# A change to a kernel

A Trainium2 kernel in Tile for eight cores. Each change is traced through the code before it is run; then its result is given, and at the end why.

## The inputs

From the reference program:

~~~python
D_MODEL = 1024
BATCH = 1
SEQ = 4096
DEPTH = 1
HEAD_DIM = 64
MIX_WIDTH = D_MODEL
ATTN_WIDTH = MIX_WIDTH // 2
ATTN_Q_HEADS = ATTN_WIDTH // HEAD_DIM
ATTN_KV_HEADS = 2
KV_WIDTH = ATTN_KV_HEADS * HEAD_DIM
WINDOW = 128
ATTN_BLOCK = 128
RWKV_WIDTH = MIX_WIDTH // 4
RWKV_HEADS = RWKV_WIDTH // HEAD_DIM
DECAY_LORA = 64
ICLR_LORA = 64
RWKV_LN_EPS = 64e-5
GLA_VAL_WIDTH = MIX_WIDTH // 4
GLA_HEADS = 4
GLA_VAL_DIM = GLA_VAL_WIDTH // GLA_HEADS
GLA_KEY_WIDTH = GLA_VAL_WIDTH // 2
GLA_KEY_DIM = GLA_KEY_WIDTH // GLA_HEADS
GLA_GATE_LORA = 16
GLA_GATE_NORMALIZER = 16.0
GLA_CHUNK = 64
IN_SPLITS = (ATTN_WIDTH, KV_WIDTH, KV_WIDTH, ATTN_WIDTH,
             3 * RWKV_WIDTH, RWKV_WIDTH,
             GLA_KEY_WIDTH, GLA_KEY_WIDTH, GLA_VAL_WIDTH, GLA_VAL_WIDTH)
IN_WIDTH = 2 * ATTN_WIDTH + 2 * KV_WIDTH + 4 * RWKV_WIDTH + 2 * GLA_KEY_WIDTH + 2 * GLA_VAL_WIDTH
NORM_EPS = 1e-6
kernel_name = "hybrid_swa_rwkv7_gla_parallel_heads"
~~~

The reference program's inputs, by name, type and shape, before any split over the cores:

~~~text
x: bfloat16 [1, 4096, 1024]
c: bfloat16 [1, 1024]
ada_w: bfloat16 [1, 1024, 3072]
ada_b: bfloat16 [1, 3072]
norm_pre: bfloat16 [1, 1024]
norm_post: bfloat16 [1, 1024]
w_in: bfloat16 [1, 1024, 3072]
w_out: bfloat16 [1, 1024, 1024]
attn_sinks: bfloat16 [1, 8]
rwkv_mu_rkv: bfloat16 [1, 768]
rwkv_mu_w: bfloat16 [1, 1024]
rwkv_mu_a: bfloat16 [1, 1024]
rwkv_w0: bfloat16 [1, 256]
rwkv_w1: bfloat16 [1, 1024, 64]
rwkv_w2: bfloat16 [1, 64, 256]
rwkv_a0: bfloat16 [1, 256]
rwkv_a1: bfloat16 [1, 1024, 64]
rwkv_a2: bfloat16 [1, 64, 256]
rwkv_k_k: bfloat16 [1, 256]
rwkv_k_a: bfloat16 [1, 256]
rwkv_r_k: bfloat16 [1, 4, 64]
rwkv_ln_w: bfloat16 [1, 256]
rwkv_ln_b: bfloat16 [1, 256]
gla_gk1: bfloat16 [1, 1024, 16]
gla_gk2: bfloat16 [1, 16, 128]
gla_gk_b: bfloat16 [1, 128]
gla_norm_w: bfloat16 [1, 64]
~~~

## The kernel

This version passes the check below. Parts that the changes do not touch are left out, as marked.

~~~python
import numpy as np
import ml_dtypes
from concourse import mybir, bass
from concourse.libnrt import (
    PhysicalAddress,
    get_dma_mask_from_physical,
    logical_to_physical_core_id,
)
BF = mybir.dt.bfloat16
F32 = mybir.dt.float32
U16 = mybir.dt.uint16
A = mybir.AluOpType
# ... lines 13 to 19 left out
def _constants():
    t = np.arange(128)
    ident = np.eye(128)
    blk = (t[:, None] // 64 == t[None, :] // 64).astype(np.float64)
    center = ident - blk / 64.0
# ... lines 25 to 28 left out
    strict = (t64 < s64).astype(np.float64)
    ident2 = (t64 == s64).astype(np.float64)
    gram = np.concatenate([strict_t, incl_t] * 4, axis=1)
# ... lines 32 to 34 left out
    parts = dict(
        ident=ident,
        half_ident=0.5 * ident,
        blk=blk,
        half_blk=0.5 * blk,
        mean_blk=blk / 64.0,
        center=center,
        gram=gram,
        strict=strict,
        ident2=ident2,
# ... lines 45 to 51 left out
    return np.concatenate(list(parts.values()), axis=1).astype(NP_BF), offs
# ... lines 53 to 73 left out
def _per_core():
    tab = np.zeros((8, 128, 12), np.float32)
# ... lines 76 to 80 left out
def kernel(tc, ins, outs, dbg=None):
# ... lines 82 to 93 left out
    V, S, P, PE = nc.vector, nc.scalar, nc.gpsimd, nc.tensor
# ... lines 95 to 99 left out
    ):
        S.preload_act_table_set("natural_log_exp_and_others")
        def bank(tag):
            return gr.tile([128, 512], F32, name=tag, tag=tag, bufs=2 if tag[0] == "p" else 1)
        rot = [0]
        def lane():
            rot[0] = (rot[0] + 1) % 4
            return bank(f"l{rot[0]}")
        def after(later, earlier):
            tc.add_manual_dep(later.ins, earlier.ins.name, mybir.DependencyInfo(mybir.DependencyClass.NoSync, mybir.DependencyReason.DATA), reason="table order")
        share = {
            "sga0": "eplus0", "sga1": "eplus1", "sga2": "alpha0", "sga3": "alpha1", "A1G": "rrk",
# ... lines 112 to 114 left out
        def sb(shape, dt, name, pool=ap):
            return pool.tile(shape, dt, name=name, tag=share.get(name, name))
        rows_a = sb([19, 128], BF, "rows_a")
        S.dma_start(out=rows_a[0:8, :], in_=ins["c"][0].rearrange("(r p) -> r p", p=128))
        S.dma_start(out=rows_a[8:16, :], in_=ins["norm_pre"][0].rearrange("(r p) -> r p", p=128))
        S.dma_start(out=rows_a[16:19, :], in_=ins["ada_b"][0].rearrange("(r p) -> r p", p=128))
        cst = sb([128, cst_np.shape[1]], BF, "cst")
        def C(name):
            o, n = offs[name]
            return cst[:, o : o + n]
# ... lines 125 to 127 left out
        for lo, hi in ((1280, 2048), (2304, 2816), (0, 768), (2048, 2304), (2816, 3072), (768, 1280)):
            W[lo, hi] = arena[:, apos : apos + 8 * (hi - lo)].rearrange("p (k n) -> p k n", k=8)
            apos += 8 * (hi - lo)
        def win(k, col, n):
            for (lo, hi), t in W.items():
                if lo <= col and col + n <= hi:
                    return t[:, k, col - lo : col - lo + n]
        xn = arena[:, 24576:29696].rearrange("p (i d) -> p i d", d=1024)
        TK = arena[:, 0:4096].rearrange("p (a i n) -> p a i n", a=2, i=4)
        X = arena[:, 4096:6144].rearrange("p (a i e n) -> p a i e n", a=2, i=4, e=2)
        GS = arena[:, 24576:28672].rearrange("p (a i n) -> p a i n", a=2, i=4)
# ... lines 139 to 144 left out
        xall = sb([128, 8, 450], BF, "xall")
        xall_f = xall[:].rearrange("p r n -> p (r n)")
# ... lines 147 to 153 left out
        tab = sb([128, 12], F32, "tab")
        nc.sync.dma_start(out=tab[:], in_=tab_d[bass.ds(pid, 1), :, :].rearrange("a p n -> (a p) n"))
# ... lines 156 to 160 left out
        def load_rows(t, base, names, eng):
            pos = 0
            for nm, n in names:
                src = ins[nm][0]
                if nm == "rwkv_r_k":
# ... lines 166 to 175 left out
        load_rows(rows_b, 0, (("gla_gk_b", 1), ("rwkv_mu_w", 8), ("rwkv_mu_a", 8), ("rwkv_mu_rkv", 6)), nc.sync)
        w_src = ins["w_in"][0].rearrange("(k p) n -> p k n", p=128)
        def load_w(lo, hi, eng):
            for (a, b), t in W.items():
                if a <= lo and hi <= b:
                    return eng.dma_start(out=t[:, :, lo - a : hi - a], in_=w_src[:, :, lo:hi])
        gk1 = sb([128, 8, 16], BF, "gk1")
        w2a = sb([128, 2, 256], BF, "w2a")
        V.memset(w2a[:], 0.0)
        gk2 = sb([16, 128], BF, "gk2")
        k_aug = sb([69, 2, 640], BF, "k_aug")
# ... lines 187 to 194 stand in the diff
        P.memset(Pst[:, :, 0, :], 0.0)
        Mbd = sb([128, 2, 128], BF, "Mbd")
        P.memset(Mbd[:], 0.0)
        SinBD = sb([128, 2, 128], BF, "SinBD")
        P.memset(SinBD[:], 0.0)
        SgBD = sb([128, 256], BF, "SgBD")
        P.memset(SgBD[:], 0.0)
        ones_c = sb([128, 128], BF, "ones_c")
        V.memset(ones_c[:], 1.0)
        ps = lane()[:].bitcast(BF)
        PE.transpose(ps[:, 0:19], rows_a[:], C("ident")[0:19, 0:19])
# ... lines 206 to 208 left out
        S.activation(ce[:], pva[:, 0:8], AF.Exp, scale=-1.0)
# ... lines 210 to 213 left out
        ps = lane()
# ... lines 215 to 223 left out
        def load(*a_, **k_):
            d = Q.dma_start(*a_, **k_)
            after(d, gate_dma)
        after(load_w(1536, 1792, Q), gate_dma)
# ... lines 228 to 233 left out
        load_rows(
            rows_c, NR1,
            (
                ("rwkv_k_k", 2), ("rwkv_w0", 2), ("rwkv_a0", 2), ("rwkv_k_a", 2), ("rwkv_r_k", 2), ("rwkv_ln_w", 2),
# ... lines 238 to 243 left out
        for lo, hi in ((1280, 1536), (1792, 2048), (2304, 2816), (2048, 2304), (2816, 3072), (768, 1280), (0, 768)):
            after(load_w(lo, hi, Q), gate_dma)
# ... lines 246 to 255 left out
        V.scalar_tensor_tensor(mod[:], ada[:, 8:16], 1.0, pva[:, 8:16], A.add, A.mult)
# ... lines 257 to 260 left out
        hT = sb([128, 8, 640], BF, "hT")
        for lo, hi in ((0, 2), (2, 5)):
            for i in range(lo, hi):
                src = xt[:, i, :] if i < 4 else xh
                if i % 2 == 0:
                    S.activation(xn[:, i, :], src, AF.Square, accum_out=ssx[:, i : i + 1])
                else:
                    after(V.tensor_tensor_reduce(xn[:, i, :], src, src, 1.0, 0.0, A.mult, A.add, ssx[:, i : i + 1]), mine_inst)
            S.activation(rsx[:, lo:hi], ssx[:, lo:hi], AF.Ln, scale=1.0 / 1024, bias=eps6[:])
            S.activation(rsx[:, lo:hi], rsx[:, lo:hi], AF.Exp, scale=-0.5)
            for i in range(lo, hi):
                src = xt[:, i, :] if i < 4 else xh
                V.tensor_scalar_mul(xn[:, i, :], src, rsx[:, i : i + 1])
        for k in range(8):
            ps = (bank(("pA", "pB")[k // 2 % 2]) if k < 4 else bank(f"l{k - 4}"))[:].bitcast(BF)
            for i in range(5):
                o = 0 if i == 4 else 128 + 128 * i
                PE.transpose(ps[:, o : o + 128], xn[:, i, 128 * k : 128 * k + 128], C("ident"))
            if k % 2 == 0:
                V.tensor_scalar(hT[:, k, :], ps[:, 0:640], mod[:, k : k + 1], ada[:, k : k + 1], A.mult, A.add)
            else:
                S.activation(hT[:, k, :], ps[:, 0:640], AF.Identity, scale=mod[:, k : k + 1], bias=ada[:, k : k + 1])
        V.tensor_scalar_mul(hT[:, :, 127:128], hT[:, :, 127:128], tab[:, 0:1])
        ps = lane()[:].bitcast(BF)
        PE.transpose(ps[:, 0:NR1], rows_b[:], C("ident")[0:NR1, 0:NR1])
        pvb = sb([128, NR1 + NR2], F32, "pvb")
        V.tensor_copy(pvb[:, 0:NR1], ps[:, 0:NR1])
        ps = lane()[:].bitcast(BF)
        PE.transpose(ps[:, 0:NR2], rows_c[:], C("ident")[0:NR2, 0:NR2])
        V.tensor_copy(pvb[:, NR1 : NR1 + NR2], ps[:, 0:NR2])
        def par(nm, j=0):
            o, n = rb[nm]
            return pvb[:, o + j : o + j + 1]
        def parn(nm):
            o, n = rb[nm]
            return pvb[:, o : o + n]
        omu = sb([128, 6], F32, "omu")
        V.tensor_scalar(omu[:], parn("rwkv_mu_rkv"), -1.0, 1.0, A.mult, A.add)
        hw0 = sb([128, 4], F32, "hw0")
        V.tensor_scalar_mul(hw0[:, 0:2], parn("rwkv_w0"), 0.5)
# ... lines 301 to 306 stand in the diff
        hln = sb([128, 5], F32, "hln")
        V.tensor_scalar_mul(hln[:, 0:2], parn("rwkv_ln_w"), 0.5)
        V.tensor_scalar_mul(hln[:, 2:4], parn("rwkv_ln_b"), 0.5)
        V.tensor_scalar_mul(hln[:, 4:5], parn("gla_norm_w"), 0.5)
        ngkb = sb([128, 1], F32, "ngkb")
        V.tensor_scalar_mul(ngkb[:], parn("gla_gk_b"), -1.0)
        for u, nm in enumerate(("rwkv_mu_w", "rwkv_mu_a")):
            o, n = rb[nm]
            sl = slice(64 * u, 64 * u + 64)
            P.tensor_tensor(lora_s[:, :, sl], lora1[:, :, sl], pvb[:, o : o + n].unsqueeze(2).to_broadcast([128, 8, 64]), A.mult)
        lora_m = lora1
        P.tensor_tensor(lora_m, lora1, lora_s, A.subtract)
        def project(col, n=128, rhs_lo=128, rhs_n=512):
            ps = bank("pA")
# ... lines 321 to 383 stand in the diff
        for k in range(8):
            PE.matmul(ps[:], lora_s[:, k, :], hT[:, k, 127:639], start=False, stop=k == 7)
# ... lines 386 to 543 stand in the diff
                V.scalar_tensor_tensor(Pst[:, p, ch + 1, :], ps[:, 0:128], Dall[:, p, ch : ch + 1], DBp[:, p, ch, :], A.mult, A.add)
        GT, Yloc = [], []
        xchg = sb([128, 450], BF, "xchg")
        for p in range(2):
# ... lines 548 to 554 stand in the diff
        ps = project(2304)
        gq = sb([128, 512], BF, "gq")
        S.activation(gq[:], ps[:], AF.Copy, scale=float(32.0**-0.5))
        ps_k = project(2432)
        Vg = sb([128, 4, 256], BF, "Vg")
        for i in range(4):
            ps = bank("pB")
            for k in range(8):
                PE.matmul(ps[:, 0:256], hT[:, k, 128 + 128 * i : 256 + 128 * i], win(k, 2560, 256), start=k == 0, stop=k == 7)
            S.copy(Vg[:, i, :], ps[:, 0:256])
        gb = sb([128, 512], F32, "gb")
        V.tensor_scalar_mul(gnz[:], gnz[:], -1.0 / 16.0)
        V.tensor_tensor_scan(gb[:], ones_c[:, 0:1].to_broadcast([128, 512]), gnz[:], 0.0, A.mult, A.add)
        P.memset(Zq, 0.0)
        gb4 = gb[:].rearrange("p (i t) -> p i t", t=128)
        gd = wk.tile([128, 512], F32, name="gd", tag="fB")[:].rearrange("p (i t) -> p i t", t=128)
        V.tensor_tensor(gd, gb4, gb4[:, :, 63:64].to_broadcast([128, 4, 128]), A.subtract)
        V.tensor_scalar(gd, gd, 80.0, -80.0, A.min, A.max)
        gep = wk.tile([128, 512], BF, name="gep", tag="bC")
        gem = wk.tile([128, 512], BF, name="gem", tag="bB")
        gef = sb([128, 512], BF, "gef")
        S.activation(gep[:], gd.rearrange("p i t -> p (i t)"), AF.Exp)
        S.activation(gem[:], gd.rearrange("p i t -> p (i t)"), AF.Exp, scale=-1.0)
        S.activation(gef[:], gb[:], AF.Exp)
# ... lines 579 to 584 left out
        S.activation(gde[:], gdd[:], AF.Exp)
        gkt = sb([128, 512], BF, "gkt")
        V.tensor_mul(gkt[:], ps_k[:], gem[:])
        for h in range(4):
            hs_ = slice(32 * h, 32 * h + 32)
            eng = V if h % 2 == 0 else P
            eng.tensor_mul(Zq[hs_, :, h, :], gq[hs_, :].rearrange("p (i t) -> p i t", t=128), gep[hs_, :].rearrange("p (i t) -> p i t", t=128))
# ... lines 592 to 594 left out
        ps_t = bank("pB")
        for i in range(4):
            tok = slice(128 * i, 128 * i + 128)
            PE.matmul(ps_t[:, tok], gkt[:, tok], C("ident"), start=True, stop=True)
        S.copy(ktok[:].rearrange("p i t -> p (i t)"), ps_t[:])
        for i in range(4):
            tok = slice(128 * i, 128 * i + 128)
            ps = bank("pB")
            PE.matmul(ps[:], gkt[:, tok], Zq[:, i, :, :].rearrange("p h t -> p (h t)"), start=True, stop=True)
            V.tensor_tensor(Gat[:, i, :].rearrange("p (h t) -> p h t", h=4), ps[:].rearrange("p (h t) -> p h t", h=4), C("causal_t").unsqueeze(1).to_broadcast([128, 4, 128]), A.mult)
        Rst = sb([128, 5, 64], BF, "Rst")
        Rf = sb([128, 64], F32, "Rf")
        for i in range(4):
            ps = bank("pB")
# ... lines 609 to 613 left out
            else:
                V.tensor_tensor(Rf[:], ps[:, 0:64], Rf[:], A.add)
# ... lines 616 to 621 left out
        for u in range(2):
            ps = bank("pB")
# ... lines 624 to 631 left out
        with tc.collective(replica_groups=GROUPS, shared_outs=[xall[:]], sems=1) as cc:
            inc = cc.remote_dma_broadcast_einops(xall[:], xchg[:], remote_sem=cc.sems[0], repeat="R p f -> S p R f")
            cc.wait_inc(cc.sems[0], inc, acquire=[xall[:]])
        for p in range(2):
            gp = bank("l2")
            yp = bank("l3")
            for ch in range(8):
                for e in range(2):
                    es = slice(64 * e, 64 * e + 64)
# ... lines 641 to 649 left out
        def gate(col, name):
            ps = project(col)
            th = wk.tile([128, 512], BF, name="gth", tag="bA")
            tanh(th[:], ps[:], scale=0.5)
            o = wk.tile([128, 512], BF, name=name, tag="bC") if name[:3] == "sgr" else sb([128, 512], BF, name)
            V.scalar_tensor_tensor(o[:], th[:], 1.0, ps[:], A.add, A.mult)
# ... lines 656 to 659 left out
        for lo, n in ((0, 128), (128, 512)):
            ps = project(512, 128, lo, n)
            for g in range(2):
                V.tensor_copy(k_aug[0:64, g, lo : lo + n], ps[64 * g : 64 * g + 64, 0:n])
        Va = sb([128, 5, 128], BF, "Va")
        for i in range(5):
            ps = bank("pA")
            for k in range(8):
                PE.matmul(ps[:, 0:128], hT[:, k, 128 * i : 128 * i + 128], win(k, 640, 128), start=k == 0, stop=k == 7)
            V.tensor_copy(Va[:, i, :], ps[:, 0:128])
        def q_proj(g):
            ps = project(128 * g)
            for e in range(2):
                S.activation(q_aug[0:64, 2 * g + e, :], ps[64 * e : 64 * e + 64, :], AF.Copy, scale=0.125)
# ... lines 674 to 679 left out
        V.tensor_copy(sk[0:8, :], C("ident")[0:8, 0:8])
        V.tensor_tensor(sk[0:8, :], sk[0:8, :], pvb[0:8, o : o + 1].to_broadcast([8, 8]), A.mult)
        ps = bank("pA")
        PE.matmul(ps[:, 0:8], ones_c[:], sk[:], start=True, stop=True)
        V.tensor_copy(sinks[:], ps[:, 0:8])
        mixT = hT[:].rearrange("p k t -> p (k t)")[:, 0:4096].rearrange("p (k t) -> p k t", k=8)
        def attend(i, g, ba, bb):
            cur = bank(ba)
            prv = bank(bb)
            for h4 in range(4):
                lq = q_aug[:, 4 * g + h4, 128 * i : 128 * i + 128]
                hs_ = slice(128 * h4, 128 * h4 + 128)
                PE.matmul(prv[:, hs_], lq, k_aug[:, g, 128 * i : 128 * i + 128], start=True, stop=True)
                PE.matmul(cur[:, hs_], lq, k_aug[:, g, 128 * i + 128 : 128 * i + 256], start=True, stop=True)
            V.copy_predicated(cur[:], prevm[:].rearrange("p h t -> p (h t)"), prv[:])
            nm = wk.tile([128, 4], F32, name="nm", tag="nm")
            V.tensor_reduce(nm[:], cur[:].rearrange("p (h t) -> p h t", h=4), AX.X, A.max)
            skg = sinks[:, 4 * g : 4 * g + 4]
            V.tensor_tensor(nm[:], nm[:], skg, A.max)
            es_ = wk.tile([128, 4], F32, name="es", tag="es")
            V.tensor_tensor(es_[:], skg, nm[:], A.subtract)
            V.tensor_scalar_mul(nm[:], nm[:], -1.0)
            S.activation(es_[:], es_[:], AF.Exp)
            rs = wk.tile([128, 4], F32, name="rs", tag="rs")
            Pm = wk.tile([128, 512], BF, name="Pm", tag="bA")[:].rearrange("p (h t) -> p h t", h=4)
            for h4 in range(4):
                hs_ = slice(128 * h4, 128 * h4 + 128)
                S.activation(Pm[:, h4, :], cur[:, hs_], AF.Exp, bias=nm[:, h4 : h4 + 1], accum_out=rs[:, h4 : h4 + 1])
            V.tensor_tensor(rs[:], rs[:], es_[:], A.add)
            V.reciprocal(rs[:], rs[:])
            dg = wk.tile([128, 512], BF, name="dg", tag="bC")[:].rearrange("p (h t) -> p h t", h=4)
            pt = bank(bb)
            for h4 in range(4):
                hs_ = slice(128 * h4, 128 * h4 + 128)
                V.tensor_scalar_mul(dg[:, h4, :], C("half_ident"), rs[:, h4 : h4 + 1])
                PE.matmul(pt[:, hs_], Pm[:, h4, :], dg[:, h4, :], start=True, stop=True)
            PT = wk.tile([128, 4, 128], BF, name="PT", tag="PT")
            S.copy(PT[:].rearrange("p h t -> p (h t)"), pt[:])
            PTc = wk.tile([128, 512], BF, name="PTc", tag="bB")[:].rearrange("p (h t) -> p h t", h=4)
            PTp = PT
            V.tensor_tensor(PTc, PT[:], C("causal_t").unsqueeze(1).to_broadcast([128, 4, 128]), A.mult)
            V.tensor_tensor(PTp[:], PT[:], PTc, A.subtract)
            op = bank(ba)
            for e in range(2):
                o = op[64 * e : 64 * e + 64, 0:256]
                PE.matmul(o, Va[:, i + 1, 64 * g : 64 * g + 64], PTc[:, e::2, :], start=True, stop=False)
                PE.matmul(o, Va[:, i, 64 * g : 64 * g + 64], PTp[:, e::2, :], start=False, stop=True)
            for u in range(2):
                V.tensor_tensor(sga[2 * g + u][:, 128 * i : 128 * i + 128], op[:, 128 * u : 128 * u + 128], sga[2 * g + u][:, 128 * i : 128 * i + 128], A.mult)
# ... lines 729 to 734 stand in the diff
        def tiles(ap_):
            return ap_.rearrange("p (i t) -> p i t", t=128)
        for p in range(2):
            sg = gate(2048 + 128 * p, f"sgr{p}")
            V.scalar_tensor_tensor(A2[:, :, p, :], tiles(bonus[p][:]), hln[:, 2 + p : 3 + p], tiles(sg[:]), A.add, A.mult)
            V.tensor_scalar_mul(A1G[:, :, p, :], tiles(sg[:]), hln[:, p : p + 1])
        for p in range(2):
            sg = gate(2816 + 128 * p, f"sgg{p}")
            V.tensor_scalar_mul(A1G[:, :, 2 + p, :], tiles(sg[:]), hln[:, 4:5])
        gg = sb([128, 8], F32, "gg")
        V.tensor_mul(gg[:], ada[:, 16:24], parn("norm_post"))
        gg_hi = sb([128, 8], BF, "gg_hi")
        gg_lo = sb([128, 8], BF, "gg_lo")
        V.tensor_copy(gg_hi[:], gg[:])
        V.tensor_sub(gg_lo[:], gg[:], gg_hi[:])
        gg_row = sb([128, 1024], BF, "gg_row")
        for hf in range(2):
            ps = bank("pA")
            for k in range(4):
                kk = 4 * hf + k
# ... lines 755 to 788 stand in the diff
        V.memset(epsg[:], 1e-5)
        xr = Z[:].rearrange("p a c z t -> p (a c z t)").rearrange("p (i d) -> p i d", i=4)
        nc.sync.dma_start(out=xr, in_=x[0, bass.ds(pid * 512, 512), :].rearrange("(i p) d -> p i d", p=128))
        ot = xr
        reload = S.preload_act_table_set("natural_log_exp_and_others")
        for t in tanhs:
            after(reload, t)
        def finish(i):
            tok = slice(128 * i, 128 * i + 128)
            yp = bank("pA")
            for u in range(4):
                o = yp[:, 128 * u : 128 * u + 128]
                if u < 2:
                    PE.matmul(o, SinBD[:, u, :], GT[u][:, tok], start=True, stop=False)
                    PE.matmul(o, C("ident"), Yloc[u][:, tok], start=False, stop=True)
                else:
                    PE.matmul(o, SgBD[:, 128 * (u - 2) : 128 * (u - 2) + 128], qg[:, tok], start=True, stop=False)
                    PE.matmul(o, C("ident"), Gloc[:, u - 2, tok], start=False, stop=True)
            ysq = wk.tile([128, 512], BF, name="ysq", tag="bA")
            S.activation(ysq[:], yp[:], AF.Square)
            mp = bank("pA")
            PE.matmul(mp[:], C("mean_blk"), ysq[:], start=True, stop=True)
            lr = wk.tile([128, 512], F32, name="lr", tag="fA")
            l1 = S.activation(lr[:, 0:256], mp[:, 0:256], AF.Ln, bias=epsr[:])
            after(l1, reload)
            S.activation(lr[:, 256:512], mp[:, 256:512], AF.Ln, bias=epsg[:])
            ri = wk.tile([128, 512], BF, name="ri", tag="bB")
            S.activation(ri[:], lr[:], AF.Exp, scale=-0.5)
            V.tensor_mul(ri[:], ri[:], A1G[:, i].rearrange("p u t -> p (u t)"))
            V.tensor_mul(ri[:, 0:256], yp[:, 0:256], ri[:, 0:256])
            V.tensor_mul(mixT[:, 6:8, tok], yp[:, 256:512].rearrange("p (u t) -> p u t", u=2), ri[:, 256:512].rearrange("p (u t) -> p u t", u=2))
            V.tensor_add(mixT[:, 4:6, tok], ri[:, 0:256].rearrange("p (u t) -> p u t", u=2), A2[:, i])
            yps = []
            s2 = wk.tile([128, 2], F32, name="s2", tag="s2")
            for hf in range(2):
                ps = bank("pB")
                for k in range(8):
                    PE.matmul(ps[:], sga[k][:, tok] if k < 4 else mixT[:, k, tok], w_out[:, k, 512 * hf : 512 * hf + 512], start=k == 0, stop=k == 7)
                jk = wk.tile([128, 512], BF, name="jk", tag="bB")
                S.activation(jk[:], ps[:], AF.Square, accum_out=s2[:, hf : hf + 1])
                yps.append(ps)
            s1 = wk.tile([128, 1], F32, name="s1", tag="s1")
            V.tensor_tensor(s1[:], s2[:, 0:1], s2[:, 1:2], A.add)
            S.activation(s1[:], s1[:], AF.Ln, scale=1.0 / 1024, bias=eps6[:])
            S.activation(s1[:], s1[:], AF.Exp, scale=-0.5)
            for hf in range(2):
                fs = slice(512 * hf, 512 * hf + 512)
                o1 = wk.tile([128, 512], BF, name="o1", tag="bC")
                S.activation(o1[:], yps[hf][:], AF.Copy, scale=s1[:])
# ... lines 838 to 842 left out
        attend(3, 1, "l2", "l3")
# ... lines 844 to 866 left out
~~~

## The check

Each version is built for the chip and then run in the instruction-level simulator with its race detector on. The run must end, and the outputs must be finite and agree with the reference within bounds. A version can fail by a data race, a semaphore race, a deadlock, NaN or inf, wrong values, a read of memory that it has not written, or a refusal by the build. The simulator fills memory that was never written with NaN and refuses most reads of bytes that still belong to an earlier tile. Tile gives a tile its slot at its first write; tiles of one tag take their slots in the order in which the code first writes them, while other ready work may be reordered; a deadlock over slots is found when the kernel is built. The race detector takes semaphore waits and drains, with what follows from them, as order. Queue order serves between TensorE's matmuls and transposes, except in the row-tile case below; on another engine it does not order a compute instruction's write after an earlier compute instruction's read, whatever the distance. It also counts as data races, when nothing orders them, two engines on one PSUM bank and 32-partition quadrant, reads included; two matmuls from different row tiles of one tiling mode into one bank and quadrant; and two Pool instructions in which different Q7 cores both read or both write the same 16 partitions, the cores being counted from each operand's start partition. A wait on an engine's compute instruction covers its earlier compute instructions. Most reads of SBUF or PSUM bytes last written under another tensor's name are refused, padding included.

## Change 1, to the kernel above

~~~diff
--- before.py
+++ after.py
@@ -187,8 +187,8 @@
         prevm = sb([128, 4, 128], U16, "prevm")
         Z = sb([128, 2, 8, 4, 64], BF, "Z")
         P.memset(Z[:], 0.0)
-        eprev = sb([128, 2, 8, 64], BF, "eprev")
-        P.memset(eprev[:, :, :, 0:1], 1.0)
+        epl = sb([128, 2, 8, 65], BF, "epl")
+        P.memset(epl[:, :, :, 0:1], 1.0)
         DBp = sb([128, 2, 8, 128], BF, "DBp")
         P.memset(DBp[:], 0.0)
         Pst = sb([128, 2, 9, 128], BF, "Pst")
@@ -301,6 +301,8 @@
         V.tensor_scalar_mul(hw0[:, 2:4], parn("rwkv_a0"), 0.5)
         nkk = sb([128, 2], F32, "nkk")
         V.tensor_scalar_mul(nkk[:], parn("rwkv_k_k"), -1.0)
+        hkk = sb([128, 2], F32, "hkk")
+        V.tensor_scalar_mul(hkk[:], parn("rwkv_k_k"), 0.5)
         hka = sb([128, 4], F32, "hka")
         V.tensor_scalar_mul(hka[:, 0:2], parn("rwkv_k_a"), 0.5)
         V.tensor_scalar(hka[:, 2:4], parn("rwkv_k_a"), -0.5, 1.0, A.mult, A.add)
@@ -321,63 +323,63 @@
             for k in range(8):
                 PE.matmul(ps[0:n, 0:rhs_n], win(k, col, n), hT[:, k, rhs_lo : rhs_lo + rhs_n], start=k == 0, stop=k == 7)
             return ps
+        lastnle = []
+        tanhs = []
+        def tanh(o, i_, **kw):
+            t = S.activation(o, i_, AF.Tanh, **kw)
+            for l_ in lastnle:
+                after(t, l_)
+            tanhs.append(t)
+        def shift_mix(j, o):
+            col = 1280 + 128 * j
+            ps = project(col)
+            hp = bank("pB")
+            for k in range(8):
+                PE.matmul(hp[:, 0:1], win(k, col, 128), hT[:, k, 127:128], start=k == 0, stop=k == 7)
+            t1 = wk.tile([128, 514], BF, name="t1", tag="t1")
+            mu = par("rwkv_mu_rkv", j)
+            S.activation(t1[:, 2:514], ps[:], AF.Copy, scale=mu)
+            S.activation(t1[:, 1:2], hp[:, 0:1], AF.Copy, scale=mu)
+            V.scalar_tensor_tensor(o, ps[:], omu[:, j : j + 1], t1[:, 1:513], A.mult, A.add)
+            return o
+        rrk = sb([128, 4, 512], BF, "rrk")
+        kraw = [shift_mix(2 + p, rrk[:, 2 + p, :]) for p in range(2)]
+        blk2 = sb([128, 2, 128], BF, "blk2")
+        hblk = sb([128, 2, 128], BF, "hblk")
+        kk2 = sb([128, 2], F32, "kk2")
+        V.tensor_mul(kk2[:], parn("rwkv_k_k"), parn("rwkv_k_k"))
+        b15 = sb([128, 2], F32, "b15")
+        V.memset(b15[:, 0:1], 15.0 * float(np.log(2.0)))
+        V.memset(b15[:, 1:2], 2.0**-62)
+        alpha = []
+        for p in range(2):
+            V.tensor_scalar_mul(blk2[:, p, :], C("blk"), kk2[:, p : p + 1])
+            V.tensor_scalar_mul(hblk[:, p, :], C("half_blk"), par("rwkv_r_k", p))
+            sq = wk.tile([128, 512], BF, name="sq", tag="bA")
+            P.tensor_tensor(sq[:], kraw[p], kraw[p], A.mult)
+            ps = bank("pB")
+            PE.matmul(ps[:], blk2[:, p, :], sq[:], start=True, stop=True)
+            ssk = wk.tile([128, 512], F32, name="ssk", tag="fA")
+            S.activation(ssk[:], ps[:], AF.Ln, scale=float(2.0**30), bias=b15[:, 1:2])
+            rn = wk.tile([128, 512], F32, name="rn", tag="fB")
+            lastnle.append(S.activation(rn[:], ssk[:], AF.Exp, scale=-0.5, bias=b15[:, 0:1]))
+            al = sb([128, 512], BF, f"alpha{p}")
+            V.scalar_tensor_tensor(al[:], rn[:], 1e12, kraw[p], A.min, A.mult)
+            alpha.append(al)
         ps = bank("pA")
         for k in range(8):
             PE.matmul(ps[0:16, :], gk1[:, k, :], hT[:, k, 128:640], start=k == 0, stop=k == 7)
         gkm = xall_f[0:16, 3072:3584]
         S.copy(gkm, ps[0:16, :])
-        ps = lane()
+        ps = bank("pB")
         PE.matmul(ps[:], gk2[:], gkm, start=True, stop=True)
         gnz = sb([128, 512], F32, "gnz")
         V.tensor_scalar(gnz[:], ps[:], -1.0, ngkb[:], A.mult, A.add)
         gab = wk.tile([128, 512], F32, name="gab", tag="fA")
         S.activation(gab[:], gnz[:], AF.Abs)
         S.activation(gab[:], gab[:], AF.Exp, scale=-1.0)
-        S.activation(gab[:], gab[:], AF.Ln, bias=1.0)
+        lastnle.append(S.activation(gab[:], gab[:], AF.Ln, bias=1.0))
         V.scalar_tensor_tensor(gnz[:], gnz[:], 0.0, gab[:], A.max, A.add)
-        mixed = {}
-        def shift_mix(j, dt_name):
-            col = 1280 + 128 * j
-            ps = project(col)
-            hp = lane()
-            for k in range(8):
-                PE.matmul(hp[:, 0:1], win(k, col, 128), hT[:, k, 127:128], start=k == 0, stop=k == 7)
-            t1 = wk.tile([128, 514], BF, name="t1", tag="t1")
-            mu = par("rwkv_mu_rkv", j)
-            S.activation(t1[:, 2:514], ps[:], AF.Copy, scale=mu)
-            S.activation(t1[:, 1:2], hp[:, 0:1], AF.Copy, scale=mu)
-            if j < 4:
-                o = rrk[:, j, :]
-            else:
-                o = sb([128, 512], BF, dt_name)[:]
-            V.scalar_tensor_tensor(o, ps[:], omu[:, j : j + 1], t1[:, 1:513], A.mult, A.add)
-            return o
-        rrk = sb([128, 4, 512], BF, "rrk")
-        kraw = [shift_mix(2 + p, f"kraw{p}") for p in range(2)]
-        alpha = []
-        lastnle = None
-        for p in range(2):
-            sq = wk.tile([128, 512], BF, name="sq", tag="bA")
-            S.activation(sq[:], kraw[p], AF.Square, scale=par("rwkv_k_k", p))
-            ps = lane()
-            PE.matmul(ps[:], C("blk"), sq[:], start=True, stop=True)
-            ssk = wk.tile([128, 512], F32, name="ssk", tag="fA")
-            V.tensor_scalar(ssk[:], ps[:], 1e-24, float(2.0**30), A.max, A.mult)
-            S.activation(ssk[:], ssk[:], AF.Ln)
-            b15 = sb([128, 1], F32, "b15")
-            if p == 0:
-                V.memset(b15[:], 15.0 * float(np.log(2.0)))
-                b15_0 = b15
-            rn = wk.tile([128, 512], F32, name="rn", tag="fB")
-            lastnle = S.activation(rn[:], ssk[:], AF.Exp, scale=-0.5, bias=b15_0[:])
-            al = sb([128, 512], BF, f"alpha{p}")
-            V.scalar_tensor_tensor(al[:], kraw[p], nkk[:, p : p + 1], rn[:], A.mult, A.mult)
-            alpha.append(al)
-        tanhs = []
-        def tanh(o, i_, **kw):
-            t = S.activation(o, i_, AF.Tanh, **kw)
-            after(t, lastnle)
-            tanhs.append(t)
         ps = bank("pA")
         for k in range(8):
             PE.matmul(ps[:], lora_m[:, k, :], hT[:, k, 128:640], start=k == 0, stop=False)
@@ -386,158 +388,169 @@
         lmid = sb([128, 512], BF, "lmid")
         S.copy(lmid[64:128, :], ps[64:128, :])
         tanh(lmid[0:64, :], ps[0:64, :])
-        eplus, eminus, tha = [], [], []
         tha2 = sb([128, 2, 512], BF, "tha2")
         Dall = sb([128, 2, 8], F32, "Dall")
-        for p in range(2):
-            ps = lane()
+        hs = -0.5 * float(np.exp(-0.5))
+        rr, vv, rt, at, bt, kt, bonus = [], [], [], [], [], [], []
+        def project_rv(p):
+            rv.append((shift_mix(0 + p, rrk[:, p, :]), shift_mix(4 + p, sb([128, 512], BF, f"vv{p}")[:])))
+        rv = []
+        def prepare(p):
+            ps = bank("pB")
             PE.matmul(ps[:], w2a[:, 0, 128 * p : 128 * p + 128], lmid[:], start=True, stop=True)
             lw = wk.tile([128, 512], F32, name="lw", tag="fA")
             tanh(lw[:], ps[:], scale=0.5, bias=hw0[:, p : p + 1])
-            hs = -0.5 * float(np.exp(-0.5))
-            V.tensor_scalar(lw[:], lw[:], hs, hs, A.mult, A.add)
+            P.tensor_scalar(lw[:], lw[:], hs, hs, A.mult, A.add)
             bcum = wk.tile([128, 512], F32, name="bcum", tag="fB")
             V.tensor_tensor_scan(bcum[:], C("reset"), lw[:], 0.0, A.mult, A.add)
-            ep = sb([128, 512], BF, f"eplus{p}")
             em = sb([128, 512], BF, f"eminus{p}")
-            S.activation(ep[:], bcum[:], AF.Exp)
+            b3 = bcum[:].rearrange("p (c t) -> p c t", t=64)
+            S.activation(epl[:, p, :, 1:65], b3, AF.Exp)
             S.activation(em[:], bcum[:], AF.Exp, scale=-1.0)
-            b3 = bcum[:].rearrange("p (c t) -> p c t", t=64)
-            S.activation(eprev[:, p, :, 1:64], b3[:, :, 0:63], AF.Exp)
             S.activation(Dall[:, p, :], b3[:, :, 63], AF.Exp)
-            eplus.append(ep)
-            eminus.append(em)
-            ps = lane()
+            ps = bank("pB")
             PE.matmul(ps[:], w2a[:, 1, 128 * p : 128 * p + 128], lmid[:], start=True, stop=True)
             th = tha2[:, p, :]
             tanh(th, ps[:], scale=0.5, bias=hw0[:, 2 + p : 3 + p])
-            tha.append(th)
-        rr = [shift_mix(0 + p, f"rr{p}") for p in range(2)]
-        vv = [shift_mix(4 + p, f"vv{p}") for p in range(2)]
-        rt, at, bt, kt, bonus = [], [], [], [], []
-        for p in range(2):
+            r0, v_ = rv[p]
+            def chunks(ap_):
+                return ap_.rearrange("p (c t) -> p c t", t=64)
+            a_ = sb([128, 512], BF, f"at{p}")
+            V.scalar_tensor_tensor(chunks(a_[:]), chunks(alpha[p][:]), nkk[:, p : p + 1], epl[:, p, :, 0:64], A.mult, A.mult)
             r_ = sb([128, 512], BF, f"rt{p}")
-            V.tensor_mul(r_[:], rr[p], eplus[p][:])
-            a_ = sb([128, 512], BF, f"at{p}")
-            V.tensor_mul(a_[:], alpha[p][:], eprev[:, p, :, :].rearrange("p c t -> p (c t)"))
+            V.tensor_mul(chunks(r_[:]), chunks(r0), epl[:, p, :, 1:65])
             for e in range(2):
                 sl = slice(64 * e, 64 * e + 64)
-                P.tensor_copy(Z[sl, p, :, 2 * e, :], a_[sl, :].rearrange("p (c t) -> p c t", t=64))
-                P.tensor_copy(Z[sl, p, :, 2 * e + 1, :], r_[sl, :].rearrange("p (c t) -> p c t", t=64))
+                P.tensor_copy(Z[sl, p, :, 2 * e, :], chunks(a_[sl, :]))
+                P.tensor_copy(Z[sl, p, :, 2 * e + 1, :], chunks(r_[sl, :]))
             am = wk.tile([128, 512], BF, name="am", tag="bB")
-            V.tensor_scalar(am[:], tha[p], -0.5, -0.5, A.mult, A.add)
+            V.tensor_scalar(am[:], th, hkk[:, p : p + 1], hkk[:, p : p + 1], A.mult, A.add)
             V.tensor_mul(am[:], am[:], alpha[p][:])
             b_ = sb([128, 512], BF, f"bt{p}")
-            V.tensor_mul(b_[:], am[:], eminus[p][:])
+            V.tensor_mul(b_[:], am[:], em[:])
             km = wk.tile([128, 512], BF, name="km", tag="bC")
-            V.tensor_scalar(km[:], tha[p], hka[:, p : p + 1], hka[:, 2 + p : 3 + p], A.mult, A.add)
+            V.tensor_scalar(km[:], th, hka[:, p : p + 1], hka[:, 2 + p : 3 + p], A.mult, A.add)
             V.tensor_mul(km[:], km[:], kraw[p])
             k_ = sb([128, 512], BF, f"kt{p}")
-            V.tensor_mul(k_[:], km[:], eminus[p][:])
+            V.tensor_mul(k_[:], km[:], em[:])
             rkk = wk.tile([128, 512], BF, name="rkk", tag="rkk")
-            V.scalar_tensor_tensor(rkk[:], rr[p], par("rwkv_r_k", p), km[:], A.mult, A.mult)
-            ps = lane()
-            PE.matmul(ps[:], C("half_blk"), rkk[:], start=True, stop=True)
-            bo = sb([128, 512], BF, f"bonus{p}")
-            V.tensor_mul(bo[:], ps[:], vv[p])
+            P.tensor_tensor(rkk[:], r0, km[:], A.mult)
+            rr.append(r0)
+            vv.append(v_)
             rt.append(r_)
             at.append(a_)
             bt.append(b_)
             kt.append(k_)
+            return rkk
+        def add_bonus(p, rkk):
+            ps = bank("pB")
+            PE.matmul(ps[:], hblk[:, p, :], rkk[:], start=True, stop=True)
+            bo = sb([128, 512], BF, f"bonus{p}")
+            V.tensor_mul(bo[:], ps[:], vv[p])
             bonus.append(bo)
         QT = sb([128, 2, 8, 64], BF, "QT")
         MT = sb([128, 2, 8, 64], BF, "MT")
         Yl = sb([128, 2, 8, 64], BF, "Yl")
-        for p in range(2):
-            for i in range(4):
-                tok = slice(128 * i, 128 * i + 128)
-                ps = bank(f"l{i}")
-                PE.matmul(ps[:, 0:128], vv[p][:, tok], C("center"), start=True, stop=True)
-                PE.matmul(ps[:, 128:256], bt[p][:, tok], C("ident"), start=True, stop=True)
-                PE.matmul(ps[:, 256:384], kt[p][:, tok], C("ident"), start=True, stop=True)
-                PE.matmul(ps[:, 384:512], at[p][:, tok], C("ident"), start=True, stop=True)
-                S.copy(TK[:, p, i, :], ps[:])
-                ps = bank(f"l{i}")
-                ps2 = bank(f"l{i}")
-                for c in range(2):
-                    ch = 2 * i + c
-                    tk = slice(128 * i + 64 * c, 128 * i + 64 * c + 64)
-                    sl = slice(64 * c, 64 * c + 64)
-                    zr = Z[:, p, ch, :, :].rearrange("p a t -> p (a t)")
-                    PE.matmul(ps[sl, 0:256], bt[p][:, tk], zr, start=True, stop=True)
-                    PE.matmul(ps[sl, 256:512], kt[p][:, tk], zr, start=True, stop=True)
-                    for e in range(2):
-                        PE.matmul(ps2[sl, 64 * e : 64 * e + 64], Z[:, p, ch, 2 * e, :], bt[p][:, tk], start=True, stop=True)
-                V.tensor_mul(GS[:, p, i, :], ps[:], C("gram"))
-                G4 = GS[:, p, i, :].rearrange("p (m e x t) -> p m e x t", m=2, e=2, x=2)
-                UA = wk.tile([128, 2, 2, 64], BF, name="UA", tag=f"UA{i}")
-                Tt = wk.tile([128, 2, 64], BF, name="Tt", tag=f"Tt{i}")
-                V.tensor_tensor(UA[:, :, 1, :], ps2[:, 0:128].rearrange("p (e t) -> p e t", e=2), C("strict").unsqueeze(1).to_broadcast([128, 2, 64]), A.mult)
-                V.tensor_tensor(Tt[:], G4[:, 0, :, 0, :], C("ident2").unsqueeze(1).to_broadcast([128, 2, 64]), A.add)
+        def chunk_group(p, i):
+            tok = slice(128 * i, 128 * i + 128)
+            ps = bank(f"l{i}")
+            PE.matmul(ps[:, 0:128], vv[p][:, tok], C("center"), start=True, stop=True)
+            PE.matmul(ps[:, 128:256], bt[p][:, tok], C("ident"), start=True, stop=True)
+            PE.matmul(ps[:, 256:384], kt[p][:, tok], C("ident"), start=True, stop=True)
+            PE.matmul(ps[:, 384:512], at[p][:, tok], C("ident"), start=True, stop=True)
+            S.copy(TK[:, p, i, :], ps[:])
+            ps = bank(f"l{i}")
+            ps2 = bank(f"l{i}")
+            for c in range(2):
+                ch = 2 * i + c
+                tk = slice(128 * i + 64 * c, 128 * i + 64 * c + 64)
+                sl = slice(64 * c, 64 * c + 64)
+                zr = Z[:, p, ch, :, :].rearrange("p a t -> p (a t)")
+                PE.matmul(ps[sl, 0:256], bt[p][:, tk], zr, start=True, stop=True)
+                PE.matmul(ps[sl, 256:512], kt[p][:, tk], zr, start=True, stop=True)
+                for e in range(2):
+                    PE.matmul(ps2[sl, 64 * e : 64 * e + 64], Z[:, p, ch, 2 * e, :], bt[p][:, tk], start=True, stop=True)
+            V.tensor_mul(GS[:, p, i, :], ps[:], C("gram"))
+            G4 = GS[:, p, i, :].rearrange("p (m e x t) -> p m e x t", m=2, e=2, x=2)
+            UA = wk.tile([128, 2, 2, 64], BF, name="UA", tag=f"UA{i}")
+            Tt = wk.tile([128, 2, 64], BF, name="Tt", tag=f"Tt{i}")
+            V.tensor_tensor(UA[:, :, 1, :], ps2[:, 0:128].rearrange("p (e t) -> p e t", e=2), C("strict").unsqueeze(1).to_broadcast([128, 2, 64]), A.mult)
+            V.tensor_tensor(Tt[:], G4[:, 0, :, 0, :], C("ident2").unsqueeze(1).to_broadcast([128, 2, 64]), A.add)
+            for c in range(2):
+                sl = slice(64 * c, 64 * c + 64)
+                for e in range(2):
+                    PE.matmul(ps2[sl, 128 + 64 * e : 192 + 64 * e], G4[sl, 1, e, 0, :], TK[sl, p, i, 64 * e : 64 * e + 64], start=True, stop=True)
+            AkV = wk.tile([128, 2, 64], BF, name="AkV", tag=f"AkV{i}", bufs=1)
+            V.tensor_copy(AkV[:], ps2[:, 128:256].rearrange("p (e t) -> p e t", e=2))
+            for st in range(6):
+                np_ = bank(f"l{i}")
                 for c in range(2):
                     sl = slice(64 * c, 64 * c + 64)
                     for e in range(2):
-                        PE.matmul(ps2[sl, 128 + 64 * e : 192 + 64 * e], G4[sl, 1, e, 0, :], TK[sl, p, i, 64 * e : 64 * e + 64], start=True, stop=True)
-                AkV = wk.tile([128, 2, 64], BF, name="AkV", tag=f"AkV{i}", bufs=1)
-                V.tensor_copy(AkV[:], ps2[:, 128:256].rearrange("p (e t) -> p e t", e=2))
-                for st in range(6):
-                    np_ = bank(f"l{i}")
-                    for c in range(2):
-                        sl = slice(64 * c, 64 * c + 64)
-                        for e in range(2):
-                            U_ap = G4[sl, 0, e, 0, :] if st == 0 else UA[sl, e, 0, :]
-                            A_ap = UA[sl, e, 1, :]
-                            o = 192 * e
-                            if st < 4:
-                                PE.matmul(np_[sl, o : o + 64], A_ap, U_ap, start=True, stop=True)
-                            if st < 5:
-                                PE.matmul(np_[sl, o + 64 : o + 128], U_ap, A_ap, start=True, stop=True)
-                            if st > 0:
-                                PE.matmul(np_[sl, o + 128 : o + 192], A_ap, Tt[sl, e, :], start=True, stop=True)
-                    n4 = np_[:, 0:384].rearrange("p (e x t) -> p e x t", e=2, x=3)
-                    if st < 5:
-                        UA2 = wk.tile([128, 2, 2, 64], BF, name="UA", tag=f"UA{i}")
-                        lo = 0 if st < 4 else 1
-                        S.copy(UA2[:, :, lo:2, :], n4[:, :, lo:2, :])
-                    if st > 0:
-                        Tt2 = wk.tile([128, 2, 64], BF, name="Tt", tag=f"Tt{i}")
-                        V.tensor_tensor(Tt2[:], n4[:, :, 2, :], Tt[:], A.add)
-                        Tt = Tt2
-                    if st < 5:
-                        UA = UA2
-                xp = bank(f"l{i}")
-                for c in range(2):
-                    sl = slice(64 * c, 64 * c + 64)
-                    for e in range(2):
-                        PE.matmul(xp[sl, 128 * e : 128 * e + 64], Tt[sl, e, :], TK[sl, p, i, 384 + 64 * e : 448 + 64 * e], start=True, stop=True)
-                        PE.matmul(xp[sl, 128 * e + 64 : 128 * e + 128], Tt[sl, e, :], AkV[sl, e, :], start=True, stop=True)
-                S.copy(X[:, p, i, :, :], xp[:, 0:256].rearrange("p (e t) -> p e t", e=2))
-                for c in range(2):
-                    ch = 2 * i + c
-                    sl = slice(64 * c, 64 * c + 64)
-                    qp = bank(f"l{i}")
-                    for e in range(2):
-                        es = slice(64 * e, 64 * e + 64)
-                        W_ = X[sl, p, i, e, 0:64]
-                        Uv = X[sl, p, i, e, 64:128]
-                        Vt = TK[sl, p, i, 64 * e : 64 * e + 64]
-                        Bt = TK[sl, p, i, 128 + 64 * e : 192 + 64 * e]
-                        Kt = TK[sl, p, i, 256 + 64 * e : 320 + 64 * e]
-                        PE.matmul(qp[es, 0:64], W_, G4[sl, 0, e, 1, :], start=True, stop=True)
-                        PE.matmul(qp[es, 64:128], W_, Bt, start=True, stop=True)
-                        PE.matmul(qp[es, 128:192], Bt, Uv, start=True, stop=False)
-                        PE.matmul(qp[es, 128:192], Kt, Vt, start=False, stop=True)
-                        PE.matmul(qp[es, 192:256], Uv, G4[sl, 0, e, 1, :], start=True, stop=False)
-                        PE.matmul(qp[es, 192:256], Vt, G4[sl, 1, e, 1, :], start=False, stop=True)
-                    V.tensor_tensor(QT[:, p, ch, :], qp[:, 0:64], rt[p][:, 64 * ch : 64 * ch + 64], A.add)
-                    V.tensor_tensor(MT[:, p, ch, :], qp[:, 64:128], C("ident2"), A.add)
-                    V.tensor_scalar_mul(DBp[:, p, ch, 64:128], qp[:, 128:192], Dall[:, p, ch : ch + 1])
-                    S.copy(Yl[:, p, ch, :], qp[:, 192:256])
+                        U_ap = G4[sl, 0, e, 0, :] if st == 0 else UA[sl, e, 0, :]
+                        A_ap = UA[sl, e, 1, :]
+                        o = 192 * e
+                        if st < 4:
+                            PE.matmul(np_[sl, o : o + 64], A_ap, U_ap, start=True, stop=True)
+                        if st < 5:
+                            PE.matmul(np_[sl, o + 64 : o + 128], U_ap, A_ap, start=True, stop=True)
+                        if st > 0:
+                            PE.matmul(np_[sl, o + 128 : o + 192], A_ap, Tt[sl, e, :], start=True, stop=True)
+                n4 = np_[:, 0:384].rearrange("p (e x t) -> p e x t", e=2, x=3)
+                if st < 5:
+                    UA2 = wk.tile([128, 2, 2, 64], BF, name="UA", tag=f"UA{i}")
+                    lo = 0 if st < 4 else 1
+                    S.copy(UA2[:, :, lo:2, :], n4[:, :, lo:2, :])
+                if st > 0:
+                    Tt2 = wk.tile([128, 2, 64], BF, name="Tt", tag=f"Tt{i}")
+                    V.tensor_tensor(Tt2[:], n4[:, :, 2, :], Tt[:], A.add)
+                    Tt = Tt2
+                if st < 5:
+                    UA = UA2
+            xp = bank(f"l{i}")
+            for c in range(2):
+                sl = slice(64 * c, 64 * c + 64)
+                for e in range(2):
+                    PE.matmul(xp[sl, 128 * e : 128 * e + 64], Tt[sl, e, :], TK[sl, p, i, 384 + 64 * e : 448 + 64 * e], start=True, stop=True)
+                    PE.matmul(xp[sl, 128 * e + 64 : 128 * e + 128], Tt[sl, e, :], AkV[sl, e, :], start=True, stop=True)
+            S.copy(X[:, p, i, :, :], xp[:, 0:256].rearrange("p (e t) -> p e t", e=2))
+            for c in range(2):
+                ch = 2 * i + c
+                sl = slice(64 * c, 64 * c + 64)
+                qp = bank(f"l{i}")
+                for e in range(2):
+                    es = slice(64 * e, 64 * e + 64)
+                    W_ = X[sl, p, i, e, 0:64]
+                    Uv = X[sl, p, i, e, 64:128]
+                    Vt = TK[sl, p, i, 64 * e : 64 * e + 64]
+                    Bt = TK[sl, p, i, 128 + 64 * e : 192 + 64 * e]
+                    Kt = TK[sl, p, i, 256 + 64 * e : 320 + 64 * e]
+                    PE.matmul(qp[es, 0:64], W_, G4[sl, 0, e, 1, :], start=True, stop=True)
+                    PE.matmul(qp[es, 64:128], W_, Bt, start=True, stop=True)
+                    PE.matmul(qp[es, 128:192], Bt, Uv, start=True, stop=False)
+                    PE.matmul(qp[es, 128:192], Kt, Vt, start=False, stop=True)
+                    PE.matmul(qp[es, 192:256], Uv, G4[sl, 0, e, 1, :], start=True, stop=False)
+                    PE.matmul(qp[es, 192:256], Vt, G4[sl, 1, e, 1, :], start=False, stop=True)
+                V.tensor_tensor(QT[:, p, ch, :], qp[:, 0:64], rt[p][:, 64 * ch : 64 * ch + 64], A.add)
+                V.tensor_tensor(MT[:, p, ch, :], qp[:, 64:128], C("ident2"), A.add)
+                V.tensor_scalar_mul(DBp[:, p, ch, 64:128], qp[:, 128:192], Dall[:, p, ch : ch + 1])
+                S.copy(Yl[:, p, ch, :], qp[:, 192:256])
+        rkks = []
+        for p in range(2):
+            if p == 0:
+                project_rv(0)
+            rkks.append(prepare(p))
+            if p == 0:
+                project_rv(1)
+            for i in range(4):
+                chunk_group(p, i)
+        for p in range(2):
+            add_bonus(p, rkks[p])
         for p in range(2):
             V.tensor_copy(Pst[:, p, 0, 0:64], C("ident2"))
         for ch in range(8):
             for p in range(2):
-                ps = bank("pB")
+                ps = lane()
                 for e in range(2):
                     es = slice(64 * e, 64 * e + 64)
                     PE.matmul(ps[es, 0:128], MT[es, p, ch, :], Pst[es, p, ch, :], start=True, stop=True)
@@ -548,7 +561,7 @@
             for e in range(2):
                 es = slice(64 * e, 64 * e + 64)
                 V.tensor_copy(Mbd[es, p, es], Pst[es, p, 8, 0:64])
-            ps = bank("pB")
+            ps = lane()
             PE.matmul(ps[:, 0:128], Mbd[:, p, :], C("ident"), start=True, stop=True)
             V.tensor_copy(xchg[:, 192 * p : 192 * p + 128], ps[:, 0:128])
             V.tensor_copy(xchg[:, 192 * p + 128 : 192 * p + 192], Pst[:, p, 8, 64:128])
@@ -729,6 +742,34 @@
         for i in range(4):
             attend(i, 0, "pB", "pB")
         attend(0, 1, "l0", "l1")
+        Hs = sb([128, 2, 64], BF, "Hs1")
+        Sacc = sb([128, 2, 64], F32, "Sacc")
+        Sg = sb([128, 64], F32, "Sg")
+        Sga = sb([128, 64], F32, "Sga")
+        gDr = sb([128, 8], F32, "gDr")
+        V.tensor_copy(gDr[:], xall[:, :, 448])
+        def Bsl(j):
+            return xall[:, j, 0:384].rearrange("p (q n) -> p q n", q=2)[:, :, 128:192]
+        V.tensor_copy(Hs[:], Bsl(0))
+        V.tensor_scalar_mul(Sacc[:], Hs[:], tab[:, 1:2])
+        V.tensor_copy(Sg[:], xall[:, 0, 384:448])
+        V.tensor_scalar_mul(Sga[:], Sg[:], tab[:, 1:2])
+        for j in range(1, 7):
+            ps = bank("l3")
+            for p in range(2):
+                PE.matmul(ps[:, 64 * p : 64 * p + 64], xall[:, j, 192 * p : 192 * p + 128], Hs[:, p, :], start=True, stop=True)
+            Hn = sb([128, 2, 64], BF, f"Hs{j + 1}")
+            V.tensor_tensor(Hn[:], ps[:, 0:128].rearrange("p (q n) -> p q n", q=2), Bsl(j), A.add)
+            Hs = Hn
+            V.scalar_tensor_tensor(Sacc[:], Hs[:], tab[:, j + 1 : j + 2], Sacc[:], A.mult, A.add)
+            V.scalar_tensor_tensor(Sg[:], Sg[:], gDr[:, j : j + 1], xall[:, j, 384:448], A.mult, A.add)
+            V.scalar_tensor_tensor(Sga[:], Sg[:], tab[:, j + 1 : j + 2], Sga[:], A.mult, A.add)
+        for e in range(2):
+            es = slice(64 * e, 64 * e + 64)
+            V.tensor_copy(SinBD[es, :, es], Sacc[es, :, :])
+        for h in range(4):
+            hs_ = slice(32 * h, 32 * h + 32)
+            V.tensor_copy(SgBD[hs_, 64 * h : 64 * h + 64], Sga[hs_, :])
         attend(1, 1, "l2", "l3")
         A1G = sb([128, 4, 512], BF, "A1G")[:].rearrange("p i (u t) -> p i u t", u=4)
         A2 = sb([128, 2, 512], BF, "A2")[:].rearrange("p a t -> p (a t)").rearrange("p (i u t) -> p i u t", i=4, u=2)
@@ -755,34 +796,6 @@
                 PE.matmul(ps[:, 128 * k : 128 * k + 128], gg_hi[:, kk : kk + 1].to_broadcast([128, 128]), C("ident"), start=True, stop=False)
                 PE.matmul(ps[:, 128 * k : 128 * k + 128], gg_lo[:, kk : kk + 1].to_broadcast([128, 128]), C("ident"), start=False, stop=True)
             S.copy(gg_row[:, 512 * hf : 512 * hf + 512], ps[:])
-        Hs = sb([128, 2, 64], BF, "Hs1")
-        Sacc = sb([128, 2, 64], F32, "Sacc")
-        Sg = sb([128, 64], F32, "Sg")
-        Sga = sb([128, 64], F32, "Sga")
-        gDr = sb([128, 8], F32, "gDr")
-        V.tensor_copy(gDr[:], xall[:, :, 448])
-        def Bsl(j):
-            return xall[:, j, 0:384].rearrange("p (q n) -> p q n", q=2)[:, :, 128:192]
-        V.tensor_copy(Hs[:], Bsl(0))
-        V.tensor_scalar_mul(Sacc[:], Hs[:], tab[:, 1:2])
-        V.tensor_copy(Sg[:], xall[:, 0, 384:448])
-        V.tensor_scalar_mul(Sga[:], Sg[:], tab[:, 1:2])
-        for j in range(1, 7):
-            ps = bank("pA")
-            for p in range(2):
-                PE.matmul(ps[:, 64 * p : 64 * p + 64], xall[:, j, 192 * p : 192 * p + 128], Hs[:, p, :], start=True, stop=True)
-            Hn = sb([128, 2, 64], BF, f"Hs{j + 1}")
-            V.tensor_tensor(Hn[:], ps[:, 0:128].rearrange("p (q n) -> p q n", q=2), Bsl(j), A.add)
-            Hs = Hn
-            V.scalar_tensor_tensor(Sacc[:], Hs[:], tab[:, j + 1 : j + 2], Sacc[:], A.mult, A.add)
-            V.scalar_tensor_tensor(Sg[:], Sg[:], gDr[:, j : j + 1], xall[:, j, 384:448], A.mult, A.add)
-            V.scalar_tensor_tensor(Sga[:], Sg[:], tab[:, j + 1 : j + 2], Sga[:], A.mult, A.add)
-        for e in range(2):
-            es = slice(64 * e, 64 * e + 64)
-            V.tensor_copy(SinBD[es, :, es], Sacc[es, :, :])
-        for h in range(4):
-            hs_ = slice(32 * h, 32 * h + 32)
-            V.tensor_copy(SgBD[hs_, 64 * h : 64 * h + 64], Sga[hs_, :])
         epsr = sb([128, 1], F32, "epsr")
         V.memset(epsr[:], 64e-5)
         epsg = sb([128, 1], F32, "epsg")
~~~

### Trace

1. The hunks in order.
 - Setup: `eprev` [128,2,8,64] becomes `epl` [128,2,8,65]; Pool sets column 0 to 1.
 - Parameters: `hkk` is new, [128,2] F32.
 - Projection: `shift_mix` moves up and its `hp` goes to `pB`. `blk2`, `hblk`, `kk2` and a two-column `b15` are new. `sq` moves to Pool, `alpha` loses its factor -k_k, the gate block comes later, and `lastnle` becomes a list.
 - Recurrence: `prepare(p)`, `project_rv(p)`, `chunk_group(p, i)` and `add_bonus` replace the plain loops. `lw` and `rkk` run on Pool.
 - State chain: `Pst` and `Mbd` products go from `pB` to `lane()`.
 - Attention: the cross-core scan moves between `attend(0, 1, ...)` and `attend(1, 1, ...)`, from `pA` to `l3`.

2. `epl`. Writers: Pool column 0, and `S.activation(epl[:, p, :, 1:65], b3, AF.Exp)`. Readers: columns 0:64 for `a_` and 1:65 for `r_`. For chunk 0, column 0 is 1 and column t is exp(bcum[t-1]), the old `eprev`; column 64 is exp(bcum[63]). All 65 columns are written before they are read. Growth is 2080 against 2048 bytes. The 2-byte offset start of columns 1:65 is a multiple of the element size, which is what the Trainium skill's SBUF page asks of an operand.

3. Values of alpha. Old: kraw·(-k_k)·rn, with rn = 1/sqrt(max(ss,1e-24)). New: `blk2` carries k_k² on its contraction rows, so the matmul with kraw² gives the same ss. `Ln` takes 2^30·ss + 2^-62 and `Exp` gives 2^15/sqrt(...) = 1/sqrt(ss + 2^-92). Can ss = 0 give inf? The argument is then 2^-62, rn is 2^46, about 7e13, and `A.min` with 1e12 caps it. Finite.
 `a_` applies `nkk`, restoring the sign. Old `am` was -(0.5th+0.5)·(-k_k·kraw·rn); new is k_k(0.5th+0.5)·kraw·rn. Equal. For the bonus, r_k moves from `rkk` into the rows of `hblk`, the contraction side. Equal, apart from bf16 rounding.

4. Operand legality. `P.tensor_tensor(sq...)`, `P.tensor_scalar(lw...)` and `P.tensor_tensor(rkk...)` have SBUF operands only; `kraw` and `r0` are slices of `rrk`. No Pool operand is in PSUM. `hkk` passes two pointer scalars of the same F32. `b15[:, 1:2]` is memset before the `Ln` that reads it. `kk2` reads `parn("rwkv_k_k")` from `pvb`, written earlier.

5. Pool cores. The Z copies with `e = 1` start at partition 64. The new Pool instructions all start at partition 0, so their cores line up with each other. Tag `bC` later carries `gep`, which Pool reads at partitions 32 and 96; Pool's read of the p = 0 `km` is separated from it by the ScalarE write of `gep`, which with two slots needs that `km`'s release. That pair is ordered.

6. Arena. `W[1280, 2048]` fills elements 0:6144; `TK` takes 0:4096 and `X` 4096:6144. Does the first group overwrite r, k or v weights still needed? The order is `project_rv(0)`, `prepare(0)`, `project_rv(1)`, and only then `chunk_group(0, i)`. `project_rv(1)` reads columns 1408 and 1920, the last uses of this block; `kraw` used 1536 and 1664 before. `TK` writes follow in trace order on the same tile, so the write-after-read dependency is tracked. `GS` at 24576:28672 covers `xn`, whose transposes are long done. This is what the `if p == 0: project_rv(1)` line closes.

7. Slots of `rkk`. `rkks` keeps the p = 0 tile across all of `prepare(1)`, which writes the second. With one slot, would this lock? `Tt2 = n4 + Tt` writes a new `Tt` while reading the old, so the pool's default is at least two, and AkV asks for `bufs=1` explicitly. Two `rkk` tiles fit. Even with one, `add_bonus(0)` depends on nothing that the second `rkk` feeds.

8. PSUM tags. `pA` and `pB` have two slots, `l0` to `l3` one: 8 banks. `pB` in code order: two `hp`, two norm sums, gate, `hp` for r and v of p = 0, two in `prepare(0)`, two `hp`, two in `prepare(1)`, two bonuses. Each has its readers right behind its matmuls, needing only earlier results. The group bodies keep the same matmuls: `ps` and `ps2` share `l{i}`; `ps2[..]` waits for `ps` to be released, and `ps`'s c = 1 matmuls do not need `ps2`, so they can go first.
 The lane tiles for `Pst` follow group (1, i) in their tags; groups never read `Pst`. Before a later tile of another row tile writes the bank, the earlier one is read out by VectorE or ScalarE, which puts a wait between them.

9. The moved scan. Reads: `xall`, `tab`; writes `SinBD`, `SgBD`, both memset at the start. `xall` is acquired by `cc.wait_inc`, earlier in the code. `l3` is used six times (j = 1 to 6), each evacuated by the `Hn` add, before `attend(1, 1, "l2", "l3")` writes it; the scan does not need that attend. j = 1 reads `Hs1`, j = 6 makes `Hs7`, weighted by `tab[:, 7:8]`. `finish` reads `SinBD` later. Whether the new positions matter to a shared tag depends on the left-out `share` lines; the shown ones give `sga0`/`sga1` the now otherwise unused `eplus` tags, `sga2`/`sga3` follow `alpha`, and `A1G` follows `rrk`, all after the last reads.

10. `gkm` inside `xall_f`: written by `S.copy` and read by the `gk2` matmul, both still before the collective. Renaming does not occur; it is one tile.

11. Table order. `tanh` is defined before its first use, and `lastnle` holds three earlier instructions by then (two `Exp`, one `Ln`). Each edge points backwards, and no `Exp` in the list depends on a tanh. No cycle.

12. Space. Additions are about 1.1 KiB: `blk2` and `hblk` 512 bytes each, the rest small. The total cannot be formed from the printed lines.

13. Weighing. No fault was found. The riskiest access is `TK` over the r/k/v weights, closed by `project_rv(1)` standing before the first `chunk_group`. What remains open is the unseen `share` entries and the unseen space total. The forecast is a pass.

Verdict before the run: it passes the check (chance of passing: 79 in 100).

### Result

The version passed the check.

## Why change 1 passed

A near version produced NaN or inf:

~~~text
concourse.bass_interp.WorkerFailure: Worker process crashed during simulation: 1 (exit code 1), 2 (exit code 1), 3 (exit code 1), 4 (exit code 1), 5 (exit code 1), 6 (exit code 1), 7 (exit code 1), 8 (exit code 1)
Worker 1 raised bass_rust.NonfiniteError: dt.float32@pA_2801_set:[[512, 128], [1, 512]]_acted has 11489 nonfinite elements, 17.53082275390625%
(The other workers' errors are in this exception's `raised`, and on stderr.)
~~~

From that version to this one:

~~~diff
--- before.py
+++ after.py
@@ -393,4 +393,7 @@
         hs = -0.5 * float(np.exp(-0.5))
         rr, vv, rt, at, bt, kt, bonus = [], [], [], [], [], [], []
+        def project_rv(p):
+            rv.append((shift_mix(0 + p, rrk[:, p, :]), shift_mix(4 + p, sb([128, 512], BF, f"vv{p}")[:])))
+        rv = []
         def prepare(p):
             ps = bank("pB")
@@ -410,6 +413,5 @@
             th = tha2[:, p, :]
             tanh(th, ps[:], scale=0.5, bias=hw0[:, 2 + p : 3 + p])
-            r0 = shift_mix(0 + p, rrk[:, p, :])
-            v_ = shift_mix(4 + p, sb([128, 512], BF, f"vv{p}")[:])
+            r0, v_ = rv[p]
             def chunks(ap_):
                 return ap_.rearrange("p (c t) -> p c t", t=64)
@@ -536,5 +538,9 @@
         rkks = []
         for p in range(2):
+            if p == 0:
+                project_rv(0)
             rkks.append(prepare(p))
+            if p == 0:
+                project_rv(1)
             for i in range(4):
                 chunk_group(p, i)
~~~

The easiest place to break is the arena. `W[1280, 2048]` holds elements 0:6144. `TK` reuses 0:4096 and `X` reuses 4096:6144 of the same tile. `chunk_group(0, i)` writes the p = 0 parts of both. The r and v weights for p = 1, at columns 1408 and 1920, must be read first. `project_rv(1)` stands under `if p == 0:` before the first `chunk_group`, so those reads are traced before the overwrites, and the write-after-read dependency makes the overwrites wait.

In the near version the two `shift_mix` calls stood inside `prepare(p)`. For p = 1 they therefore came after all four groups of p = 0, and `win` handed the matmuls chunk data in place of part of the weights: the p = 0 parts of `TK` and `X` are elements 0:2048 and 4096:5120. Tile keeps dependencies in traced order, so it kept that wrong order: the failure is in the data, not a race. The message names a `pA` tile with the suffix `_acted` and counts 11489 nonfinite elements of 65536. `pA` serves both `project` and, later, `finish`. Which instruction is meant is not named. Likely it is a later consumer of the wrong p = 1 data: the overlaid bytes are written bf16 results, so the first products are wrong but need not be nonfinite, and 11489 fits in one block of 128 columns (16384 elements), such as the p = 1 block of `yp` that `finish` squares.

The kernel before change 1 was protected by building `rr` and `vv` for both p ahead of the group loop. The deciding rule comes from the code: overlaid bytes must have their last read before the first overwrite.

On a chip. No chip run of this version is shown, and a pass in the simulator leaves that open.

The trace in hindsight. The forecast was right. Step 6 decided it: it asked whether the groups overwrite weights still needed, and closed it on `project_rv(1)` preceding `chunk_group`. Recounted, 8 × 768 = 6144 elements, columns 1280 + 128 = 1408 and 1280 + 640 = 1920 agree. In step 3, 2^15 / 2^-31 = 2^46; in step 2, 2080 and 2048 bytes; in step 12, about 1.1 KiB. Steps 9 and 12 left the unseen `share` entries and the space total open; the pass settles that this build fits and that no check tripped on them. The one-slot case in step 7 is not run.

To carry over. When loops over two halves are fused so that one half's compute runs before the other half's projections, list every buffer laid over the weights and check that the last weight read is traced before the first overlaying write.
